# A change to a kernel

A Trainium2 kernel in Tile. Each change is traced through the code before it is run; then its result is given, and at the end why.

## The inputs

From the reference program:

~~~python
D_MODEL = 1024
BATCH = 1
SEQ = 512
DEPTH = 1
HEAD_DIM = 64
DIFF_HEADS = 8
DIFF_VDIM = 2 * HEAD_DIM
NSA_HEADS = 16
NSA_GROUPS = 4
NSA_HPG = NSA_HEADS // NSA_GROUPS
CMP_BLOCK = 32
CMP_STRIDE = 16
CMP_HIDDEN = 256
SEL_BLOCK = 64
SEL_TOP = 16
WINDOW = 512
FORCED_SCORE = 1e4
D_FF = 4 * D_MODEL
ROPE_THETA = 10000.0
EPS = 1e-6
Q_BLOCK = 128
DIFF_QK = DIFF_HEADS * 2 * HEAD_DIM
DIFF_V = DIFF_HEADS * DIFF_VDIM
NSA_Q = NSA_HEADS * HEAD_DIM
NSA_KV = NSA_GROUPS * HEAD_DIM
NSA_GATE = NSA_HEADS * 3
MERGE_GATE = 2 * D_MODEL
COLUMN_SPLITS = (DIFF_QK, DIFF_QK, DIFF_V, NSA_Q, NSA_KV, NSA_KV, NSA_KV, NSA_KV, NSA_KV, NSA_KV, NSA_GATE, MERGE_GATE)
D_IN = DIFF_QK * 2 + DIFF_V + NSA_Q + 6 * NSA_KV + NSA_GATE + MERGE_GATE
DEPTH_2 = 2
N_HEADS_A = D_MODEL // HEAD_DIM
WIDTH_A = N_HEADS_A * HEAD_DIM
N_Q_HEADS_B = D_MODEL // HEAD_DIM
N_KV_HEADS_B = 4
GROUP_B = N_Q_HEADS_B // N_KV_HEADS_B
WIDTH_B = N_Q_HEADS_B * HEAD_DIM
WINDOW_2 = 128
def setup_inputs(seed=0):
    out = dict(first_inputs(seed))
    for name, value in second_inputs(seed + 1).items():
        if name != "x":
            out[name + "_2"] = value
    return out
def setup_inputs(seed=0):
    import zlib
    import numpy as np
    out = dict(_drawn_inputs(seed))
    spreads = {}
    factors = {'ln_mix_g': 3.172,
     'diff_q_norm_g': 5.131,
     'diff_k_norm_g': 6.444,
     'diff_lambda_q1': 8.0,
     'diff_lambda_k2': 3.293,
     'diff_subln_g': 5.649,
     'nsa_q_norm_g': 8.0,
     'nsa_k_norm_g': 8.0,
     'cmp_pos_k': 8.0,
     'cmp_pos_v': 3.539,
     'ln_mlp_g': 3.121,
     'norm_a_g_2': 8.0,
     'b_forget_2': 8.0,
     'qnorm_a_g_2': 8.0,
     'knorm_a_g_2': 8.0,
     'kv_norm_g_2': 8.0,
     'knorm_b_g_2': 8.0,
     'norm_b_g_2': 8.0,
     'qnorm_b_g_2': 8.0,
     'sinks_2': 55.136}
    for name, (base, spread) in spreads.items():
        noise = np.random.default_rng([zlib.crc32(name.encode()), seed]).standard_normal(out[name].shape)
        drawn = base * np.exp(spread * noise) if base else spread * noise
        out[name] = __import__('jax').numpy.asarray(drawn.astype(out[name].dtype))
    for name, factor in factors.items():
        out[name] = (out[name] * factor).astype(out[name].dtype)
    return out
~~~

## The kernel

This version passes the check below. Parts that the changes do not touch are left out, as marked.

~~~python
import math
from contextlib import ExitStack
import numpy as np
import concourse.bass as bass
import concourse.tile as tile
from concourse import mybir
from concourse._compat import with_exitstack
F32 = mybir.dt.float32
F32R = mybir.dt.float32r
I32 = mybir.dt.int32
AF = mybir.ActivationFunctionType
ALU = mybir.AluOpType
AX = mybir.AxisListType
P = 128
S = 512
D = 1024
NT = 4
EPS = 1e-6
BIG = 1e30
def _const_layout():
    off, cur = {}, 0
    for name, n in (("ident", 128), ("mc", 512), ("mcmp", 128), ("cos", 128), ("sin", 128),
                    ("cosc", 32), ("sinc", 32), ("ms", 256), ("invf", 8), ("u", 512)):
        off[name] = (cur, n)
        cur += n
    return off, cur
# ... lines 27 to 29 left out
    def put(name, a):
        o, w = off[name]
        c[:, o:o + w] = np.asarray(a, np.float32).reshape(P, w)
    p = np.arange(P)
    k = np.arange(P)
    tri = np.where(k[None, :] > p[:, None], np.float32(BIG), np.float32(0))
    put("ident", np.eye(P))
    put("mc", np.concatenate([np.zeros((P, 384)), tri], 1))
    put("ms", np.concatenate([np.where(k[None, :] > p[:, None], 0, np.float32(BIG)), tri], 1))
    half = 32
    inv = np.power(np.float32(10000.0), -np.arange(half, dtype=np.float32) / np.float32(half)).astype(np.float32)
    pos = (np.arange(NT)[None, :] * P + p[:, None]).astype(np.float32)
    ang = (pos[:, :, None] * inv).astype(np.float32).astype(np.float64)
    put("cos", np.cos(ang))
    put("sin", np.sin(ang))
    cen = ((p % 32) * 16 + 15.5).astype(np.float32)
    ang = (cen[:, None] * inv).astype(np.float32).astype(np.float64)
    put("cosc", np.cos(ang))
    put("sinc", np.sin(ang))
    n_ = np.arange(32)
    ok = (n_ * 16 + 31 <= pos[:, :, None]) & (n_ < 31)
    put("mcmp", np.where(ok, 0, np.float32(BIG)))
    inv2 = np.power(np.float32(500000.0), -np.arange(0, 16, 2, dtype=np.float32) / np.float32(16)).astype(np.float32)
    put("invf", np.broadcast_to(inv2, (P, 8)))
    put("u", np.concatenate([(p[:, None] <= k[None, :]).astype(np.float32), np.ones((P, 384))], 1))
    return c
def two_pi_parts(n=7, bits=8):
    from fractions import Fraction
    pi = Fraction(314159265358979323846264338327950288419716939937510582097494, 10 ** 59)
    rest, out = 2 * pi, []
    for _ in range(n):
        e = math.floor(math.log2(float(rest)))
        q = Fraction(2) ** (e - bits + 1)
        v = (rest // q) * q
        out.append(float(v))
        rest -= v
    return out
TCKW = dict(schedule_with_timeline_sim=True)
class Pipe:
    def __init__(self):
        self.units = []
    def push(self, *stages):
        self.units.append(stages)
        n = len(self.units) - 1
        for k in range(max(0, n - 5), n + 1):
            if n - k < len(self.units[k]) and self.units[k][n - k] is not None:
                self.units[k][n - k]()
class Net:
    def __init__(self, ctx, tc, a, cst, out):
        self.tc, self.nc, self.a, self.out = tc, tc.nc, a, out
        nc = self.nc
        psum = bass.MemoryType.PSUM
        self.cp = ctx.enter_context(tc.tile_pool(name="cp", bufs=1))
        self.sp = ctx.enter_context(tc.tile_pool(name="sp", bufs=1))
        self.pp = ctx.enter_context(tc.tile_pool(name="pp", bufs=1, space=psum))
        self.dp = ctx.enter_context(tc.tile_pool(name="dp", bufs=1, space=bass.MemoryType.DRAM))
        self.n = 0
        self.wn = self.en = 0
        self.cst_dram = cst
        self.c_off, _ = _const_layout()
        w = self.c_off["cos"][0]
        ct = self.cp.tile([P, w], F32, name="consts")
        nc.scalar.dma_start(ct, cst[:, :w])
        self.c = {k: ct[:, o:o + n] for k, (o, n) in self.c_off.items() if o < w}
        self.ident = self.c["ident"]
        self.mhalf = self.cp.tile([P, 16], F32, name="mhalf")
        nc.gpsimd.memset(self.mhalf, -0.5)
    BUFS = dict(fa=4, yb=4, v8=2, q4=3, wh=4, wr=2, xk=4, pc=1, T3=2, T2=3, T1=3, T0=3, E1=2, p0=1, p1=2, st=4, sg=3,
                nw=4, oy=3, tab=4, sm=6, sa=12, sb=8, sd=16)
    POOL = (1, 2)
    PBUFS = dict(dn=3, s=2, tp=2, pv=1)
    def t(self, tag, shape, dt=F32):
        self.n += 1
        return self.sp.tile(shape, dt, tag=tag, name=f"{tag}_{self.n}", bufs=self.BUFS[tag])
    def ps(self, tag, shape):
        self.n += 1
        return self.pp.tile(shape, F32, tag=tag, name=f"ps{tag}_{self.n}", bufs=self.PBUFS[tag])
    def const(self, tag, first, last):
        o, (p, n) = self.c_off[first][0], self.c_off[last]
        v = self.t(tag, [P, p + n - o])
        self.nc.scalar.dma_start(v, self.cst_dram[:, o:p + n])
        return {k: v[:, a - o:a - o + m] for k, (a, m) in self.c_off.items() if o <= a <= p}
    def dram(self, name, shape):
        return self.dp.tile(shape, F32, name=name)
    def sm(self, n, dt=F32, tag="sd"):
        return self.t("sm" if n > 16 else tag, [P, n], dt)
    def vec(self, name, ap):
        n = ap.shape[-1]
        v = self.sm(n)
        self.nc.sync.dma_start(v, ap.partition_broadcast(P))
        return v
    def split(self, hi, lo, x, eng=None):
        self.nc.scalar.copy(hi, x)
        (eng or self.nc.vector).tensor_sub(lo, x, hi.bitcast(F32))
    def split_scaled(self, hi, lo, x, s):
        self.nc.scalar.mul(hi, x, s)
        self.nc.vector.scalar_tensor_tensor(lo, x, s, hi.bitcast(F32), op0=ALU.mult, op1=ALU.subtract)
    def weights(self, w, nk, cols, gain=None, k0=0):
        nc = self.nc
        n = sum(c[1] for c in cols)
        per = 4 if n <= 256 else 3
        res = []
        for k in range(0, nk, per):
            m = min(per, nk - k)
            raw = self.t("wr", [P, m, n])
            o = 0
            for c0, cn in cols:
                nc.sync.dma_start(
                    raw[:, :, o:o + cn],
                    w[(k0 + k) * P:(k0 + k + m) * P, c0:c0 + cn].rearrange("(c p) n -> p c n", p=P))
                o += cn
            step = 2 if n <= 256 else 1
            for i0 in range(0, m, step):
                i1 = min(i0 + step, m)
                u = self.t("wh", [P, 2, i1 - i0, n], F32R)
                hi, lo, r = u[:, 0], u[:, 1], raw[:, i0:i1]
                if gain is not None:
                    for i in range(i1 - i0):
                        g = gain[:, k0 + k + i0 + i:k0 + k + i0 + i + 1]
                        nc.gpsimd.tensor_scalar(r[:, i], r[:, i], g, 1.0, op0=ALU.mult, op1=ALU.mult)
                self.wn += 1
                self.split(hi, lo, r, nc.gpsimd if self.wn % self.POOL[1] < self.POOL[0] else None)
                res.append([(hi[:, i], lo[:, i]) for i in range(i1 - i0)])
        return res
    def mm3(self, ps, left, right, start, stop):
        nc = self.nc
        (lh, ll), (rh, rl) = left, right
        nc.tensor.matmul(ps, lh, rh, start=start, stop=False)
        nc.tensor.matmul(ps, lh, rl, start=False, stop=False)
        nc.tensor.matmul(ps, ll, rh, start=False, stop=stop)
    def dense_tok(self, x, w, n, evac, single=False):
        nk = sum(len(u) for u in w)
        cut = lambda v, t: tuple(a[:, t * P:(t + 1) * P] for a in v)
        if single:
            for t in range(NT):
                ps = self.ps("dn", [P, 1, n])
                k = 0
                for u in w:
                    for wk in u:
                        self.mm3(ps[:, 0], cut(x[k], t), wk, k == 0, k == nk - 1)
                        k += 1
                evac(ps, t, 1)
            return
        per = 2 if n <= 256 else 1
        pss = [self.ps("dn" if i < 3 else "s", [P, per, n]) for i in range(NT // per)]
        k0 = 0
        for u in w:
            last = k0 + len(u) == nk
            for t in range(NT):
                for i, wk in enumerate(u):
                    self.mm3(pss[t // per][:, t % per], cut(x[k0 + i], t), wk, k0 + i == 0 and t % per == 0,
                             last and i == len(u) - 1 and t % per == per - 1)
                if last and t % per == per - 1:
                    evac(pss[t // per], t - per + 1, per)
            k0 += len(u)
    def dense_feat(self, x, w, m, evac, halves=False):
        nk = sum(len(u) for u in w)
        cut = lambda v, j: tuple(a[:, j * P:(j + 1) * P] for a in v)
        pss = [self.ps("dn", [P, S]) for _ in range(m)]
        if halves:
            for h in range(2):
                for j in range(m):
                    k = 0
                    for u in w:
                        for wk in u:
                            self.mm3(pss[j][:, h * 256:(h + 1) * 256], cut(wk, j),
                                     tuple(v[:, h * 256:(h + 1) * 256] for v in x[k]), k == 0, k == nk - 1)
                            k += 1
                    if h == 1:
                        evac(j, pss[j])
            return
        k0 = 0
        for u in w:
            last = k0 + len(u) == nk
            for j in range(m):
                for i, wk in enumerate(u):
                    self.mm3(pss[j], cut(wk, j), x[k0 + i], k0 + i == 0, last and i == len(u) - 1)
                if last:
                    evac(j, pss[j])
            k0 += len(u)
    def rstd(self, ss, n, w, eps=None, tag="sd"):
        nc = self.nc
        v = self.sm(w, tag=tag)
        if eps is None:
            nc.gpsimd.tensor_scalar(v, ss, 1.0 / n, EPS, op0=ALU.mult, op1=ALU.add)
        else:
            nc.vector.scalar_tensor_tensor(v, ss, 1.0 / n, eps, op0=ALU.mult, op1=ALU.add)
        r = self.sm(w, tag=tag)
        nc.gpsimd.tensor_tensor(r, v, self.mhalf[:, :w], op=ALU.pow)
        return r
    def feat_tiles(self, tag):
        tl = [[self.t(tag, [P, 4, S], F32R) for _ in range(2)] for _ in range(2)]
        return tl, [(tl[0][k // 4][:, k % 4, :], tl[1][k // 4][:, k % 4, :]) for k in range(8)]
    def sumsq(self, x, acc):
        j = self.t("nw", [P, 512])
        n = x.shape[-1]
        self.nc.scalar.activation(j[:, :n], x, AF.Square, accum_out=acc)
    def norm_tile(self, tl, t, x, ss, g, tag="nw"):
        nc = self.nc
        r = self.rstd(ss, D, 1)
        for h in range(2):
            y = self.t(tag, [P, 512])
            xs = x[:, h * 512:(h + 1) * 512]
            if g is None:
                nc.vector.tensor_scalar(y, xs, r, None, op0=ALU.mult)
            else:
                nc.vector.scalar_tensor_tensor(y, xs, r, g[:, h * 512:(h + 1) * 512], op0=ALU.mult, op1=ALU.mult)
            ps = self.ps("tp", [P, 4, P])
            for c in range(4):
                nc.tensor.transpose(ps[:, c], y[:, c * P:(c + 1) * P], self.ident)
            self.split(tl[0][h][:, :, t * P:(t + 1) * P], tl[1][h][:, :, t * P:(t + 1) * P], ps)
    def gain_row(self, ap):
        g = self.t("p0", [P, D])
        self.nc.sync.dma_start(g, ap.partition_broadcast(P))
        return g
    def rope_tab(self, gvec, scale, cos, sin, nt):
        nc = self.nc
        tab = self.t("tab" if nt > 1 else "st", [P, 2, nt, 64])
        g = self.sm(64)
        nc.gpsimd.tensor_scalar(g, gvec, scale, None, op0=ALU.mult)
        gn = self.sm(64)
        nc.gpsimd.tensor_scalar(gn, gvec, -scale, None, op0=ALU.mult)
        cos = cos.rearrange("p (t d) -> p t d", d=32)
        sin = sin.rearrange("p (t d) -> p t d", d=32)
        b = lambda v: v.unsqueeze(1).to_broadcast([P, nt, 32])
        nc.gpsimd.tensor_tensor(tab[:, 0, :, 0:32], cos, b(g[:, 0:32]), op=ALU.mult)
        nc.gpsimd.tensor_tensor(tab[:, 0, :, 32:64], cos, b(g[:, 32:64]), op=ALU.mult)
        nc.gpsimd.tensor_tensor(tab[:, 1, :, 0:32], sin, b(gn[:, 32:64]), op=ALU.mult)
        nc.gpsimd.tensor_tensor(tab[:, 1, :, 32:64], sin, b(g[:, 0:32]), op=ALU.mult)
        return tab
    def head_norm(self, ps, nh):
        nc = self.nc
        v = ps.rearrange("p (h d) -> p h d", d=64)
        sq = self.t("nw", [P, nh, 64])
        nc.scalar.activation(sq.rearrange("p h d -> p (h d)"), ps, AF.Square)
        ss = self.sm(nh)
        nc.vector.tensor_reduce(ss, sq, axis=AX.X, op=ALU.add)
        return v, self.rstd(ss, 64, nh), sq
# ... lines 268 to 284 left out
    def q_stacks(self, src, gain=None, tag="st"):
        nc = self.nc
        ps = self.ps("tp", [P, S])
# ... lines 288 to 290 left out
        for h in range(2):
            st = self.t(tag, [P, S], F32R)
            a, b = slice(64 * h, 64 * h + 64), slice(64 - 64 * h, 128 - 64 * h)
            if gain is None:
                nc.scalar.copy(st[a], ps[a])
                nc.vector.tensor_sub(st[b], ps[a], st[a].bitcast(F32))
            else:
                nc.scalar.mul(st[a], ps[a], gain[a])
                nc.vector.scalar_tensor_tensor(st[b], ps[a], gain[a], st[a].bitcast(F32),
# ... lines 300 to 304 left out
        ps = self.ps("tp", [P, S])
# ... lines 306 to 315 left out
    def etile(self, t):
        return self.t(f"T{t}", [P, P * (t + 1)])
    def etiles(self, alt=False):
        self.en += 1
        tag = "E1" if alt and self.en % 2 else "T3"
        return [self.etile(t) for t in range(3)] + [self.t(tag, [P, S])]
    def score_tile(self, t, q, k, e, st, extra=None):
# ... lines 323 to 325 left out
        ps = self.ps("s", [P, S])
        qt = q[:, t * P:(t + 1) * P]
        nc.tensor.matmul(ps[:, :n], qt, kh[:, :n], start=True, stop=False)
        nc.tensor.matmul(ps[:, :n], qt, kl[:, :n], start=False, stop=(extra is None))
        if extra is not None:
            fq, fk = extra
            nc.tensor.matmul(ps[:, :n], fq[:, t * P:(t + 1) * P], fk[:, :n], start=False, stop=True)
        nc.vector.tensor_tensor_reduce(e, ps[:, :n], self.c["mc"][:, S - n:], 1.0, 3e38,
                                       ALU.add, ALU.min, st[:, t:t + 1])
        nc.scalar.activation(e, e, AF.Exp, bias=st[:, t:t + 1], scale=-1.0, accum_out=st[:, 4 + t:5 + t])
    def scores(self, q, k, e, st, extra=None):
        for t in range(NT - 1, -1, -1):
            self.score_tile(t, q, k, e[t], st, extra)
    def scale_rows(self, e, r):
        for t in range(NT):
            self.nc.gpsimd.tensor_scalar(e[t], e[t], r[:, t:t + 1], 1.0, op0=ALU.mult, op1=ALU.mult)
    def p_transposed(self, e):
        nc = self.nc
        res = []
        for js in ((0,), (1,), (2, 3)):
# ... lines 346 to 349 left out
            for j in js:
                at.append((o, (4 - j) * P))
                for t in range(j, NT):
                    nc.tensor.transpose(ps[:, o:o + P], e[t][:, j * P:(j + 1) * P], self.ident)
                    o += P
            pt = self.t("p0" if js == (0,) else "p1", [P, 2, n], F32R)
            self.split(pt[:, 0], pt[:, 1], ps[:, :n])
            res += [(pt[:, 0, a:a + w], pt[:, 1, a:a + w]) for a, w in at]
        return res
    def pv(self, ov, pt, vs, start, stop):
        nc = self.nc
        for j in range(NT):
            for i in range(2):
                nc.tensor.matmul(ov[:, j * P:], vs(j), pt[j][i], start=(start and j == 0 and i == 0),
                                 stop=(stop and j == NT - 1 and i == 1))
    def o_merge(self, y, ov, h):
        nc = self.nc
        a, b = slice(64 * h, 64 * h + 64), slice(64 - 64 * h, 128 - 64 * h)
        nc.scalar.copy(y[a], ov[b])
        nc.vector.tensor_add(y[a], y[a], ov[a])
    def recip_rows(self, st, gate=None, extra=None):
        nc = self.nc
        r = self.sm(4, tag="sa")
        nc.vector.reciprocal(r, st[:, 4:8])
        if gate is not None:
            nc.vector.tensor_tensor(r, r, gate, op=ALU.mult)
        return r
    def load_x(self, gain):
        x = self.a["x"]
        xs = []
        for i in range(2):
            xt = self.t("v8", [P, 2, D])
            for j in range(2):
                self.nc.sync.dma_start(xt[:, j], x[0, (2 * i + j) * P:(2 * i + j + 1) * P, :])
                xs.append(xt[:, j])
                if i + j == 0:
                    g = self.gain_row(gain)
        return xs, g
    def norm_all(self, xs, g):
        tl, x = self.feat_tiles("fa")
        ss = []
        for t in range(NT):
            ss.append(self.sm(1))
            self.nc.scalar.activation(self.t("xk", [P, D]), xs[t], AF.Square, accum_out=ss[t])
        for t in range(NT):
            self.norm_tile(tl, t, xs[t], ss[t], g, tag="st")
        return x
    def sigm2(self, ps):
        th = self.t("nw", [P, S])
        self.nc.scalar.activation(th, ps, AF.Tanh, scale=0.5)
        return th
    def diff_setup(self):
# ... lines 402 to 413 left out
        nl = self.cp.tile([P, 1], F32, name="neglam")
# ... lines 415 to 417 left out
        sg = self.cp.tile([P, 1], F32, name="subln")
# ... lines 419 to 421 left out
    def diff_inproj(self, p):
# ... lines 423 to 425 left out
        def part(i, c0):
            qk[i] = self.t("q4", [P, NT, 256])
            wt = self.weights(w, 8, [(c0 + 256 * p, 256)])
            self.dense_tok(self.h, wt, 256, lambda ps, t0, nt: self.qk_rope(
                ps, self.dtab[i], t0, nt, qk[i][:, t0:t0 + nt]))
        def part_v():
# ... lines 432 to 434 left out
            if p == 0:
                self.ng = ng = self.cp.tile([P, NT, 48], F32, name="ng")
                cols.append((5632, 48))
            wt = self.weights(w, 8, cols)
            def ev(ps, t0, nt):
                if p == 0:
                    v = ng[:, t0:t0 + nt]
                    nc.scalar.activation(v, ps[:, :, 256:304], AF.Tanh, scale=0.5)
                    nc.gpsimd.tensor_scalar(v, v, 0.5, 0.5, op0=ALU.mult, op1=ALU.add)
                self.split(vs[:, t0:t0 + nt, :, 0, :], vs[:, t0:t0 + nt, :, 1, :],
                           ps[:, :, 0:256].rearrange("p t (h e) -> p t h e", e=128))
            self.dense_tok(self.h, wt, sum(c[1] for c in cols), ev)
        return qk, r, (lambda: part(1, 1024), lambda: part(0, 0), part_v)
    def diff_unit(self, qk, vs, hh, dst):
        nc = self.nc
        w = {}
        def stacks():
            w["q"] = self.q_stacks(lambda t: qk[0][:, t, hh * 128:(hh + 1) * 128])
            w["k"] = self.k_stacks(lambda t: qk[1][:, t, hh * 128:(hh + 1) * 128])
# ... lines 454 to 466 left out
        def values():
            pt = self.p_transposed(w["e"])
            o = self.t("oy", [P, NT, 128])
            for tp in range(2):
                po = self.ps("pv", [P, 2, 2, 128])
                for i in range(2):
                    t = tp * 2 + i
                    dst_ps = po[:, i].rearrange("p c e -> p (c e)")
                    for j in range(t + 1):
                        rhs = vs["v"][:, j, hh].rearrange("p c e -> p (c e)")
                        for part in range(2):
                            nc.tensor.matmul(dst_ps, pt[j][part][:, (t - j) * P:(t - j + 1) * P], rhs,
                                             start=(j == 0 and part == 0), stop=(j == t and part == 1))
                osl = o[:, tp * 2:tp * 2 + 2]
                nc.scalar.copy(osl, po[:, :, 0])
# ... lines 482 to 492 left out
        def finish():
            ps = self.ps("tp", [P, S])
            for t in range(NT):
                nc.tensor.transpose(ps[:, t * P:(t + 1) * P], w["o"][:, t], self.ident)
            hi, lo = dst()
            self.split_scaled(hi, lo, ps, self.subln)
        return stacks, softmax, values, finish
    def y_store(self, tag, small=()):
        tiles = {}
        def get(k):
            if k in small:
                if k not in tiles:
                    tiles[k] = self.t("xk", [P, 1, 2, S], F32R)
                v = tiles[k][:, 0]
            else:
                if k // 2 * 2 not in tiles:
                    tiles[k // 2 * 2] = self.t(tag, [P, 2, 2, S], F32R)
                v = tiles[k // 2 * 2][:, k % 2]
            return v[:, 0], v[:, 1]
        return get
    def nsa_cmp_in(self, i):
        nc = self.nc
        if i == 0:
            self.kcvc = self.dram("kcvc", [S, 512])
        kc = self.kcvc
        wt = self.weights(self.a["w_in"][0], 8, [(4096 + 256 * i, 256)])
        def ev(ps, t0, nt):
            s = self.t("nw", [P, nt, 256])
            nc.scalar.copy(s, ps)
            nc.sync.dma_start(
                kc[t0 * P:(t0 + nt) * P, 256 * i:256 * i + 256].rearrange("(t p) n -> p t n", p=P), s)
        self.dense_tok(self.h, wt, 256, ev)
    def nsa_setup(self):
        self.nk = [self.t("q4", [P, NT, 2, 2, 64]) for _ in range(2)]
        self.nvs = []
    def nsa_k(self, i):
        wt = self.weights(self.a["w_in"][0], 8, [((4608, 5120)[i], 256)])
        self.dense_tok(self.h, wt, 256, lambda ps, t0, nt: self.qk_rope(
            ps, self.ntab[1 + i], t0, nt, [v[:, t0:t0 + nt, :, i] for v in self.nk]))
    def nsa_v(self, i):
        self.nvs.append(self.v_inproj(self.a["w_in"][0], (4864, 5376)[i]))
    def v_inproj(self, w, c0, gain=None, x=None):
        vs = self.t("v8", [P, NT, 4, 2, 64], F32R)
        wt = self.weights(w, 8, [(c0, 256)], gain=gain)
        self.dense_tok(x or self.h, wt, 256, lambda ps, t0, nt: self.split(
            vs[:, t0:t0 + nt, :, 0, :], vs[:, t0:t0 + nt, :, 1, :],
            ps.rearrange("p t (h e) -> p t h e", e=64)))
        return vs
    def compress(self, i, pos, w1, w2):
        nc = self.nc
        kbs = []
        for half in range(2):
            kb = self.t("xk", [P, 16, 64])
            nc.gpsimd.memset(kb, 0.0)
            for g in range(4):
                src = self.kcvc[16 * half:, 256 * i + g * 64:256 * i + g * 64 + 64]
                nc.sync.dma_start(kb[g * 32:g * 32 + 31],
                                  bass.AP(src.tensor, src.offset, [[16 * 512, 31], [512, 16], [1, 64]]))
            kbs.append(kb.rearrange("p l d -> p (l d)"))
        pn = self.t("sg", [P, 128])
        nc.sync.dma_start(pn[:16], pos.rearrange("(a b) d -> a (b d)", b=2))
        pp = self.ps("tp", [P, S])
        nc.tensor.transpose(pp[:, :16], pn[:16], self.ident[:16, :16])
        pT = self.sm(16)
        nc.scalar.copy(pT, pp[:, :16])
        ps = self.ps("pv", [P, 256])
        for b in range(4):
            wt = self.weights(w1, 4, [(0, 256)], k0=4 * b)
            tp = self.ps("tp", [P, 4, P])
            for c in range(4):
                k = (b * 4 + c) % 8
                nc.tensor.transpose(tp[:, c], kbs[b // 2][:, k * P:(k + 1) * P], self.ident)
            y = self.t("sg", [P, 4, P])
            nc.vector.tensor_tensor(y, tp, pT[:, b * 4:b * 4 + 4].unsqueeze(2).to_broadcast([P, 4, P]), op=ALU.add)
            bt = self.t(("p0", "pc")[b % 2], [P, 2, 4, P], F32R)
            self.split(bt[:, 0], bt[:, 1], y)
            for c in range(4):
                self.mm3(ps, (bt[:, 0, c], bt[:, 1, c]), wt[c // 2][c % 2], b == 0 and c == 0, b == 3 and c == 3)
            if b % 2 == 0:
                yield
        u = self.t("sg", [P, 256])
        nc.scalar.activation(u, ps, AF.Square)
        nc.vector.tensor_scalar(u, u, 0.044715, 1.0, op0=ALU.mult, op1=ALU.add)
        nc.vector.tensor_tensor(u, u, ps, op=ALU.mult)
        nc.scalar.activation(u, u, AF.Tanh, scale=math.sqrt(2.0 / math.pi))
        nc.vector.scalar_tensor_tensor(u, u, 1.0, ps, op0=ALU.add, op1=ALU.mult)
        nc.vector.tensor_scalar(u, u, 0.5, None, op0=ALU.mult)
        yield u, w2
    def compress_hidden(self, uw):
        nc = self.nc
        u, w2 = uw
        tp = self.ps("tp", [P, 2, P])
        for c in range(2):
            nc.tensor.transpose(tp[:, c], u[:, c * P:(c + 1) * P], self.ident)
        w2r = self.t("sg", [P, 2, 64])
        nc.sync.dma_start(w2r, w2.rearrange("(c p) d -> p c d", p=P))
        w2s = self.t("sg", [P, 2, 2, 64], F32R)
        self.split(w2s[:, 0], w2s[:, 1], w2r)
        return tp, w2s
    def compress_k(self, uw):
        nc = self.nc
        tp, w2s = self.compress_hidden(uw)
        hs = self.t("sg", [P, 2, 2, P], F32R)
        self.split(hs[:, 0], hs[:, 1], tp)
        ps = self.ps("s", [P, 64])
        for k in range(2):
            self.mm3(ps, (hs[:, 0, k], hs[:, 1, k]), (w2s[:, 0, k], w2s[:, 1, k]), k == 0, k == 1)
        y = self.t("sg", [P, 4, 64])
        nc.scalar.copy(y[:, 0], ps)
        ss = self.sm(1)
        nc.scalar.activation(y[:, 1], y[:, 0], AF.Square, accum_out=ss)
        r = self.rstd(ss, 64, 1)
        nc.vector.tensor_scalar(y[:, 0], y[:, 0], r, None, op0=ALU.mult)
        tab = self.ntabc
        nc.vector.tensor_tensor(y[:, 2, 0:32], y[:, 0, 32:64], tab[:, 1, 0, 0:32], op=ALU.mult)
        nc.vector.tensor_tensor(y[:, 2, 32:64], y[:, 0, 0:32], tab[:, 1, 0, 32:64], op=ALU.mult)
        nc.vector.tensor_tensor(y[:, 0], y[:, 0], tab[:, 0, 0], op=ALU.mult)
        nc.vector.tensor_tensor(y[:, 0], y[:, 0], y[:, 2], op=ALU.add)
        return y[:, 0]
    def compress_k_stack(self, y):
        nc = self.nc
        kps = self.ps("tp", [P, P])
        nc.tensor.transpose(kps[:64], y, self.ident)
        kc = self.cp.tile([P, 2, P], F32R, name="kcmp")
        self.split(kc[:64, 0], kc[:64, 1], kps[:64])
        nc.sync.dma_start(kc[64:].bitcast(F32), kc[:64].bitcast(F32))
        self.kcmp = kc
    def compress_v(self, uw):
        tp, w2s = self.compress_hidden(uw)
        vc = self.t("tab", [P, 4, 2, 64], F32R)
        ps = self.ps("s", [P, 4, 64])
        hv = tp.rearrange("p c (g n) -> p c g n", n=32)
        hr = [self.t("xk", [P, 2, 4, 4, 32], F32R) for _ in range(2)]
        for c in range(2):
            src = hv[:, c].unsqueeze(2).to_broadcast([P, 4, 4, 32])
            self.split(hr[0][:, c], hr[1][:, c], src)
        for g in range(4):
            for k in range(2):
                self.mm3(ps[:, g], tuple(v[:, k, g].rearrange("p a b -> p (a b)") for v in hr),
                         (w2s[:, 0, k], w2s[:, 1, k]), k == 0, k == 1)
        self.split(vc[:, :, 0], vc[:, :, 1], ps)
        self.vcmp = vc
    def nsa_q(self, g):
        nq = self.t("q4", [P, NT, 256])
        wt = self.weights(self.a["w_in"][0], 8, [(3072 + 256 * g, 256)])
        self.dense_tok(self.h, wt, 256, lambda ps, t0, nt: self.qk_rope(
            ps, self.ntab[0], t0, nt, nq[:, t0:t0 + nt]))
        return nq
    def nsa_group(self, g, nq, ystore):
# ... lines 642 to 644 left out
        def queries(p):
            w["q"][2 * p:2 * p + 2] = self.q_stacks(lambda t: nq[g][:, t, p * 128:(p + 1) * 128], tag=("st", "sg")[p])
        def keys():
            w["k"] = self.k_stacks(lambda t: self.nk[g // 2][:, t, g % 2].rearrange("p b d -> p (b d)"))
            queries(0)
# ... lines 650 to 675 left out
        def cmp_probs():
            tp = self.ps("tp", [P, S])
            for t in range(NT):
                nc.tensor.transpose(tp[:, t * P:(t + 1) * P], w["t"][:, t].rearrange("p h n -> p (h n)"), self.ident)
            pc = self.t("pc", [P, 2, S], F32R)
            self.split(pc[:, 0], pc[:, 1], tp)
            w["p"] = pc
        def unit(hh, b):
            def softmax():
                e, st = self.etiles(True), self.sm(8, tag="sa")
                self.scores(w["q"][hh], w["k"][b], e, st)
                self.scale_rows(e, self.recip_rows(st, gate=gv[:, :, 4 * g + hh, 1 + b]))
                w[hh, b] = e
            def values():
# ... lines 690 to 695 left out
                ov = w["o"]
                self.pv(ov, pt, lambda j: self.nvs[b][:, j, g].rearrange("p c d -> p (c d)"), b == 0, False)
                if b == 0:
                    return
                rows = slice(32 * hh, 32 * hh + 32)
                vcg = self.vcmp[rows, g].rearrange("p c d -> p (c d)")
                for i in range(2):
                    nc.tensor.matmul(ov, vcg, w["p"][rows, i], start=False, stop=(i == 1))
                self.o_merge(w["y"], ov, h)
                if h == 1:
# ... lines 706 to 709 left out
    def block1_mix(self):
# ... lines 711 to 721 left out
        def diff(p, hh):
            qk, vs, _ = pairs[p]
            pipe.push(*self.diff_unit(qk, vs, hh, lambda: yd(2 * p + hh)))
# ... lines 725 to 733 left out
        pd = self.dram("pdiff", [8, P, S])
        ths = [self.dram("gate0", [8, P, S]), self.dram("gate1", [8, P, S])]
        def proj_diff(c):
            ydl = [yd(k) for k in range(8)]
            wp = self.weights(a["w_proj_diff"][0], 8, [(256 * c, 256)])
            def ev_p(j, ps):
                s = self.t("nw", [P, S])
                nc.scalar.copy(s, ps)
                nc.sync.dma_start(pd[2 * c + j], s)
            self.dense_feat(ydl, wp, 2, ev_p)
        def gate(i, c):
            wg = self.weights(a["w_in"][0], 8, [(5680 + 1024 * i + 256 * c, 256)])
            self.dense_feat(self.h, wg, 2, lambda j, ps: nc.sync.dma_start(ths[i][2 * c + j], self.sigm2(ps)))
        diff(3, 0)
        self.nsa_cmp_in(0)
        diff(3, 1)
        self.nsa_setup()
        cst = self.const("tab", "cos", "sinc")
        cos, sin = cst["cos"], cst["sin"]
        gk = lambda i: self.vec(f"nkg{i}", a["nsa_k_norm_g"][0, i])
        self.ntab = [self.rope_tab(self.vec("nqg", a["nsa_q_norm_g"][0]), -0.125, cos, sin, NT),
                     self.rope_tab(gk(1), 1.0, cos, sin, NT),
                     self.rope_tab(gk(2), 1.0, cos, sin, NT)]
        self.ntabc = self.rope_tab(gk(0), 1.0, cst["cosc"], cst["sinc"], 1)
        self.nsa_cmp_in(1)
        pipe.push()
        self.nsa_k(0)
        pipe.push()
        self.nsa_v(0)
        pipe.push()
        nq = self.nsa_q(0)
        ck = self.compress(0, a["cmp_pos_k"][0], a["cmp_k_w1"][0], a["cmp_k_w2"][0])
        cv = self.compress(1, a["cmp_pos_v"][0], a["cmp_v_w1"][0], a["cmp_v_w2"][0])
        next(ck)
        self.nsa_k(1)
        next(ck)
        self.nsa_v(1)
        uk = next(ck)
        next(cv)
        gate(0, 0)
        y = self.compress_k(uk)
        next(cv)
        uv = next(cv)
        self.compress_k_stack(y)
        gate(1, 0)
        self.compress_v(uv)
        yn = self.y_store("yb")
        nqs = [nq]
        groups = [self.nsa_group(g, nqs, yn) for g in range(4)]
        for f in groups[0][:3]:
            f()
        nqs.append(self.nsa_q(1))
        groups[0][3]()
        last = None
        fill = {}
        for c, n in enumerate((0, 1, 2, 4)):
            fill[n] = [lambda c=c: proj_diff(c)]
        fill[6] = [lambda: nqs.append(self.nsa_q(2))]
        fill[14] = [lambda: nqs.append(self.nsa_q(3))]
        for k, n in enumerate((9, 12, 17, 20, 24, 28)):
            fill[n] = [lambda k=k: gate(k % 2, 1 + k // 2)]
        for n in range(32):
            g, i = n // 8, n % 8
            softmax, values = groups[g][4][i]
            softmax()
            if last is not None:
                last()
            last = values
            if g < 3 and i in (4, 5, 7):
                groups[g + 1][(4, 5, 7).index(i)]()
            if g > 0 and i == 0:
                groups[g][3]()
            for f in fill.get(n, ()):
                f()
        last()
        tl, mt = self.feat_tiles("fa")
        ynl = [yn(k) for k in range(8)]
        for c in range(4):
            wp = self.weights(a["w_proj_nsa"][0], 8, [(256 * c, 256)])
            def ev(j, ps):
                k = 2 * c + j
                th = [self.t("nw", [P, S]) for _ in range(2)]
                for i in range(2):
                    nc.sync.dma_start(th[i], ths[i][k])
                pr = self.t("nw", [P, S])
                nc.sync.dma_start(pr, pd[k])
                nc.vector.scalar_tensor_tensor(pr, th[0], 1.0, pr, op0=ALU.add, op1=ALU.mult)
                nc.vector.scalar_tensor_tensor(th[1], th[1], 1.0, ps, op0=ALU.add, op1=ALU.mult)
                th = th[1]
                nc.vector.tensor_tensor(th, th, pr, op=ALU.add)
                self.split_scaled(mt[k][0], mt[k][1], th, 0.5)
            self.dense_feat(ynl, wp, 2, ev)
        return mt
    def out_res(self, mt, w, res_src, evac_last, tags=("v8", "v8"), cut=8):
        nc = self.nc
        r = {}
        def part(k0, k1):
            if k0 == 0:
                r["x"] = x = []
                for tag in tags:
                    for _ in range(1 if tag == "v8" else 2):
                        xt = self.t(tag, [P, 2 if tag == "v8" else 1, D])
                        for j in range(xt.shape[1]):
                            nc.sync.dma_start(xt[:, j], res_src(len(x)))
                            x.append((xt, j))
                r["ss"] = self.sm(16)
            ss = r["ss"]
            xl = [mt(k) for k in range(k0, k1)]
            for c in range(4):
                wt = self.weights(w, k1 - k0, [(256 * c, 256)], k0=k0)
                def ev(ps, t0, nt):
                    cols = slice(256 * c, 256 * c + 256)
                    xt, j = r["x"][t0]
                    if xt.shape[1] == nt or nt == 1:
                        nc.vector.tensor_add(xt[:, j:j + nt, cols], xt[:, j:j + nt, cols], ps)
                    else:
                        for i in range(nt):
                            v = r["x"][t0 + i][0][:, 0, cols]
                            nc.vector.tensor_add(v, v, ps[:, i])
                    if k1 < 8:
                        return
                    for i in range(nt):
                        t = t0 + i
                        xt, j = r["x"][t]
                        if evac_last is None:
                            nc.sync.dma_start(self.out[0, t * P:(t + 1) * P, cols], xt[:, j, cols])
                            continue
                        self.sumsq(xt[:, j, cols], ss[:, t * 4 + c:t * 4 + c + 1])
                        if c == 3:
                            s1 = self.sm(1)
                            nc.vector.tensor_reduce(s1, ss[:, t * 4:t * 4 + 4], axis=AX.X, op=ALU.add)
                            evac_last(t, xt[:, j], s1)
                self.dense_tok(xl, wt, 256, ev, single=(c == 3 and k1 == 8))
            return r["x"]
        if cut == 8:
            return part(0, 8)
        return lambda: part(0, cut), lambda: part(cut, 8)
    def mlp(self, h, xt, evac_last):
        nc, a = self.nc, self.a
        ss = self.sm(16)
        for qt in range(4):
            act = self.y_store("fa", range(4, 8) if qt % 2 == 0 else range(4))
            for c in range(4):
                wt = self.weights(a["w_mlp_up"][0], 8, [(1024 * qt + 256 * c, 256)])
                def ev(j, ps):
                    hi, lo = act(2 * c + j)
                    r = self.t("nw", [P, S])
                    nc.scalar.activation(r, ps, AF.Relu)
                    nc.vector.tensor_tensor(r, r, ps, op=ALU.mult)
                    self.wn += 1
                    self.split(hi, lo, r, self.nc.gpsimd if self.wn % self.POOL[1] < self.POOL[0] else None)
                self.dense_feat(h, wt, 2, ev, halves=(qt == 0 and c == 0))
            al = [act(k) for k in range(8)]
            for c in range(4):
                wt = self.weights(a["w_mlp_down"][0], 8, [(256 * c, 256)], k0=8 * qt)
                def ev(ps, t0, nt):
                    xv, j = xt[t0]
# ... lines 891 to 894 left out
                    for i in range(nt):
                        t = t0 + i
                        self.sumsq(x[:, i], ss[:, t * 4 + c:t * 4 + c + 1])
                        if c == 3:
                            s1 = self.sm(1)
                            nc.vector.tensor_reduce(s1, ss[:, t * 4:t * 4 + 4], axis=AX.X, op=ALU.add)
                            evac_last(t, xt[t][0][:, xt[t][1]], s1)
                self.dense_tok(al, wt, 256, ev, single=(qt == 3 and c == 3))
    def fox_inproj(self, gi, fl):
        nc, a = self.nc, self.a
        w = a["w_in_a_2"][0]
        qk, r = [None, None], {}
        def part(i, c0):
            qk[i] = self.t("q4", [P, NT, 256])
            cols = [(c0 + 256 * gi, 256)]
            f = gi == 0 and i == 1
            if f:
                cols.append((3072, 16))
            def ev(ps, t0, nt):
                if f:
                    nc.vector.tensor_tensor(fl[:, t0], ps[:, 0, 256:272], self.bf, op=ALU.add)
                if nt == 1:
                    src = ps[:, 0, 0:256]
                else:
                    src = ps.rearrange("p t n -> p (t n)")
                v, r, sq = self.head_norm(src, nt * 4)
                nc.vector.tensor_tensor(qk[i][:, t0:t0 + nt].rearrange("p t (h d) -> p (t h) d", d=64), v,
                                        r.unsqueeze(2).to_broadcast([P, nt * 4, 64]), op=ALU.mult)
            wt = self.weights(w, 8, cols)
            self.dense_tok(self.h, wt, sum(c[1] for c in cols), ev)
        def part_v():
            r["v"] = self.v_inproj(w, 2048 + 256 * gi)
        return qk, r, (lambda: part(1, 1024), lambda: part(0, 0), part_v)
    def fox_decay(self, fl):
# ... lines 929 to 931 left out
        W = 64
# ... lines 933 to 947 left out
        ps = self.ps("tp", [P, S])
# ... lines 949 to 969 left out
    def fox_units(self, gi, qk, vs, sg, ystore):
        nc = self.nc
        w = {}
        def unit(hh):
            p, h = hh // 2, hh % 2
            def stacks():
                if hh == 0:
                    fq = self.t("tab", [P, S], F32R)
                    fk = self.t("tab", [P, S], F32R)
                    for b in range(4):
                        nc.sync.dma_start(fq[32 * b:32 * b + 6].bitcast(F32), self.foxq[4 * gi + b])
                        nc.sync.dma_start(fk[32 * b:32 * b + 6].bitcast(F32), self.foxk[4 * gi + b])
                    w["f"] = fq, fk
                w["q", p] = self.q_stacks(lambda t: qk[0][:, t, p * 128:(p + 1) * 128], gain=self.gqk)
                w["k", p] = self.k_stacks(lambda t: qk[1][:, t, p * 128:(p + 1) * 128])
            def softmax():
                e, st = self.etiles(True), self.sm(8, tag="sa")
                fq, fk = w["f"]
                rows = slice(32 * hh, 32 * hh + 6)
                self.scores(w["q", p][h], w["k", p][h], e, st, extra=(fq[rows], fk[rows]))
                self.scale_rows(e, self.recip_rows(st))
                w["e", hh] = e
            def values():
                if h == 0:
                    w["y"] = self.t("oy", [P, S])
                y = w["y"]
                pt = self.p_transposed(w["e", hh])
                ov = self.ps("pv", [P, S])
                self.pv(ov, pt, lambda j: vs["v"][:, j, hh].rearrange("p c d -> p (c d)"), True, True)
                self.o_merge(y, ov, h)
                if h == 1:
                    nc.vector.tensor_tensor(y, y, sg[p], op=ALU.mult)
                    hi, lo = ystore(2 * gi + p)
                    self.split_scaled(hi, lo, y, 0.5)
            return (stacks if h == 0 else None), softmax, values
        return [unit(hh) for hh in range(4)]
    def gate_chunks(self, x, w, c0, res, gain=None):
        nc = self.nc
        wt = self.weights(w, 8, [(c0, 256)], gain=gain)
        def ev(j, ps):
            g = self.t("sg", [P, S])
            nc.scalar.activation(g, ps, AF.Tanh, scale=0.5)
            nc.vector.scalar_tensor_tensor(g, g, 1.0, ps, op0=ALU.add, op1=ALU.mult)
            res.append(g)
        self.dense_feat(x, wt, 2, ev)
    def fox(self, res_src, evac_last):
        nc, a = self.nc, self.a
        self.bf = self.vec("bforget", a["b_forget_2"][0])
        gq = self.cp.tile([P, 2], F32, name="foxg")
# ... lines 1019 to 1021 left out
        gqk = self.cp.tile([P, 1], F32, name="foxgqk")
        nc.vector.scalar_tensor_tensor(gqk, gq[:, 0:1], -0.125, gq[:, 1:2], op0=ALU.mult, op1=ALU.mult)
        self.gqk = gqk
        fl = self.cp.tile([P, NT, 16], F32, name="fl")
# ... lines 1026 to 1039 left out
        for g in range(4):
            gate(g)
            k, q, v = ins[g + 1][2] if g < 3 else (None, None, None)
            pipe.push(*units[4 * g])
            if k:
# ... lines 1045 to 1057 left out
    def rope2_setup(self):
# ... lines 1059 to 1063 left out
        W = 32
# ... lines 1065 to 1113 left out
    def swa_setup(self):
        nc, a = self.nc, self.a
        self.c.update(self.const("tab", "ms", "invf"))
        self.rope2_setup()
        self.sink = self.vec("sinks", a["sinks_2"][0])
        self.nsink = self.cp.tile([P, 16], F32, name="nsink")
        nc.vector.tensor_scalar(self.nsink, self.sink, -1.0, None, op0=ALU.mult)
        gk = self.cp.tile([P, 8], F32, name="gkv")
        nc.sync.dma_start(gk, a["kv_norm_g_2"].rearrange("(c p) -> p c", p=P))
        gb = self.cp.tile([P, 8], F32, name="gb")
        nc.sync.dma_start(gb, a["norm_b_g_2"][0].rearrange("(c p) -> p c", p=P))
        self.gkv, self.gb = gk, gb
    def swa_units(self, gi, q, kv, sg, ystore):
# ... lines 1127 to 1129 left out
        def unit(hh):
            p, h = hh // 2, hh % 2
            hd = 4 * gi + hh
            def stacks():
                if hh == 0 and gi % 2 == 0:
                    self.swk = self.k_stacks(lambda t: kk[:, t, gi * 64:gi * 64 + 128])
                if hh == 0:
                    w["k"] = self.swk[gi % 2]
                w["q", p] = self.q_stacks(lambda t: q[0][:, t, p * 128:(p + 1) * 128])
            def softmax():
# ... lines 1140 to 1143 left out
                for t in range(NT):
# ... lines 1145 to 1147 left out
                    qt = w["q", p][h][:, t * P:(t + 1) * P]
                    nc.tensor.matmul(ps[:, :n], qt, kh[:, k0:k0 + n], start=True, stop=False)
                    nc.tensor.matmul(ps[:, :n], qt, kl[:, k0:k0 + n], start=False, stop=True)
                    nc.vector.tensor_tensor_reduce(e[t], ps[:, :n], self.c["ms"][:, 256 - n:], 1.0,
                                                   self.nsink[:, hd:hd + 1], ALU.add, ALU.min, st[:, t:t + 1])
# ... lines 1153 to 1161 left out
            def values():
# ... lines 1163 to 1167 left out
                for js in ((0, 1), (2, 3)):
                    n = sum(2 if j < 3 else 1 for j in js) * P
                    ps = self.ps("tp", [P, S])
                    o = 0
                    at = []
                    for j in js:
                        m = 0
                        for t in (j, j + 1):
                            if t < NT:
                                src = e[t][:, 0:128] if t == j + 1 or t == 0 else e[t][:, 128:256]
                                nc.tensor.transpose(ps[:, o + m:o + m + P], src, self.ident)
                                m += P
                        at.append((o, m))
                        o += m
                    pt = self.t("p0" if n == 512 else "p1", [P, 2, n], F32R)
                    self.split(pt[:, 0], pt[:, 1], ps[:, :n])
                    pts += [(pt[:, 0, o_:o_ + w_], pt[:, 1, o_:o_ + w_]) for o_, w_ in at]
                ov = self.ps("pv", [P, S])
                for j in (0, 2, 1, 3):
                    for i in range(2):
                        n = pts[j][i].shape[-1]
                        nc.tensor.matmul(ov[:, j * P:j * P + n], vs[:, j, gi].rearrange("p c d -> p (c d)"),
                                         pts[j][i], start=(j == 0 and i == 0), stop=(j == 3 and i == 1))
                self.o_merge(y, ov, h)
                if h == 1:
                    nc.vector.tensor_tensor(y, y, sg[p], op=ALU.mult)
                    hi, lo = ystore(2 * gi + p)
                    self.split_scaled(hi, lo, y, 0.5)
            return (stacks if h == 0 else None), softmax, values
        return [unit(hh) for hh in range(4)]
    def swa(self, res_src):
        a = self.a
        w = a["w_in_b_2"][0]
        kk = self.t("q4", [P, NT, 256])
        wt = self.weights(a["w_kv_2"], 8, [(0, 256)], gain=self.gkv)
        self.dense_tok(self.h, wt, 256, lambda ps, t0, nt: self.qk_rope2(
            ps, self.tab2[1], t0, nt, kk[:, t0:t0 + nt]), single=True)
        vs = self.v_inproj(a["w_kv_2"], 256, gain=self.gkv)
        ys = self.y_store("fa")
        out = self.out_res(ys, a["w_out_b_2"][0], res_src, None, tags=("v8", "q4"), cut=6)
        qs = [[] for _ in range(4)]
        def inq(gi):
            q = self.t("q4", [P, NT, 256])
            qs[gi].append(q)
            wt = self.weights(w, 8, [(256 * gi, 256)], gain=self.gb)
            self.dense_tok(self.h, wt, 256, lambda ps, t0, nt: self.qk_rope2(
                ps, self.tab2[0], t0, nt, q[:, t0:t0 + nt]))
        sgs = [[] for _ in range(4)]
# ... lines 1216 to 1240 left out
        def norm_next(key, t, x, ss, g):
            nc.sync.dma_start(xd[key][t * P:(t + 1) * P, :], x)
            if key not in f:
                f[key] = self.feat_tiles("yb")
            self.norm_tile(f[key][0], t, x, ss, g)
# ... lines 1246 to 1251 left out
def tile_net(ctx, tc, args, cst, out):
    Net(ctx, tc, args, cst, out).run()
def kernel(**inputs):
    import concourse.bacc as bacc
    from concourse.bass_utils import run_bass_kernel_spmd
    nc = bacc.Bacc("TRN2", target_bir_lowering=False, num_devices=1)
    arrays, args = {}, {}
    for name, v in inputs.items():
        v = np.ascontiguousarray(v)
        arrays[f"in_{name}_dram"] = v
        args[name] = nc.dram_tensor(f"in_{name}_dram", v.shape, mybir.dt.from_np(v.dtype), kind="ExternalInput").ap()
    c = make_consts()
    arrays["in_consts_dram"] = c
    cst = nc.dram_tensor("in_consts_dram", c.shape, F32, kind="ExternalInput").ap()
    out = nc.dram_tensor("out_0_dram", (1, S, D), F32, kind="ExternalOutput").ap()
# ... lines 1267 to 1271 left out
~~~

## The check

Each version is built for the chip and then run in the instruction-level simulator with its race detector on. The run must end, and the outputs must be finite and agree with the reference within bounds. A version can fail by a data race, a semaphore race, a deadlock, NaN or inf, wrong values, a read of memory that it has not written, or a refusal by the build. The simulator fills memory that was never written with NaN and refuses most reads of bytes that still belong to an earlier tile. Tile gives a tile its slot at its first write; tiles of one tag take their slots in the order in which the code first writes them, while other ready work may be reordered; a deadlock over slots is found when the kernel is built.

## Change 1, to the kernel above

~~~diff
--- before.py
+++ after.py
@@ -97,6 +97,8 @@
     BUFS = dict(fa=4, yb=4, v8=2, q4=3, wh=4, wr=2, xk=4, pc=1, T3=2, T2=3, T1=3, T0=3, E1=2, p0=1, p1=2, st=4, sg=3,
                 nw=4, oy=3, tab=4, sm=6, sa=12, sb=8, sd=16)
     POOL = (1, 2)
+    STEP = 1
+    SINGLE = False
     PBUFS = dict(dn=3, s=2, tp=2, pv=1)
     def t(self, tag, shape, dt=F32):
         self.n += 1
@@ -138,7 +140,7 @@
                     raw[:, :, o:o + cn],
                     w[(k0 + k) * P:(k0 + k + m) * P, c0:c0 + cn].rearrange("(c p) n -> p c n", p=P))
                 o += cn
-            step = 2 if n <= 256 else 1
+            step = self.STEP if n <= 256 else 1
             for i0 in range(0, m, step):
                 i1 = min(i0 + step, m)
                 u = self.t("wh", [P, 2, i1 - i0, n], F32R)
@@ -160,7 +162,7 @@
     def dense_tok(self, x, w, n, evac, single=False):
         nk = sum(len(u) for u in w)
         cut = lambda v, t: tuple(a[:, t * P:(t + 1) * P] for a in v)
-        if single:
+        if single and self.SINGLE:
             for t in range(NT):
                 ps = self.ps("dn", [P, 1, n])
                 k = 0
@@ -567,7 +569,7 @@
             bt = self.t(("p0", "pc")[b % 2], [P, 2, 4, P], F32R)
             self.split(bt[:, 0], bt[:, 1], y)
             for c in range(4):
-                self.mm3(ps, (bt[:, 0, c], bt[:, 1, c]), wt[c // 2][c % 2], b == 0 and c == 0, b == 3 and c == 3)
+                self.mm3(ps, (bt[:, 0, c], bt[:, 1, c]), [v for u in wt for v in u][c], b == 0 and c == 0, b == 3 and c == 3)
             if b % 2 == 0:
                 yield
         u = self.t("sg", [P, 256])
@@ -801,7 +803,7 @@
             last = values
             if g < 3 and i in (4, 5, 7):
                 groups[g + 1][(4, 5, 7).index(i)]()
-            if g > 0 and i == 0:
+            if g > 0 and i == 1:
                 groups[g][3]()
             for f in fill.get(n, ()):
                 f()
~~~

### Trace

1. The hunks in order.
 - `STEP = 1`, `SINGLE = False`: two class constants.
 - `weights`: for `n <= 256`, `step` goes from 2 to 1. A "wh" tile becomes `[P, 2, 1, n]`, and `res` becomes a longer list of one-pair lists.
 - `dense_tok`: `if single and self.SINGLE` turns off the per-`t` path, so three callers take the k-outer path ("dn" PSUM, `per = 2`).
 - `compress`: the weight pick becomes a flattened list indexed by `c`.
 - `block1_mix`: `groups[g][3]()` moves from `i == 0` to `i == 1` (tags "tp", "pc", tile `w["t"]`).

2. Shapes in `weights`, n=256, nk=8: `per = 4`, so k = 0 and 4, m = 4 in both. `i0` runs 0,1,2,3, with `i1 = i0 + 1`. `hi = u[:, 0]` has shape [P,1,256] and `r = raw[:, i0:i1]` matches it. The gain index `k0 + k + i0 + i` with i=0 gives 0..7. Eight "wh" tiles now come out of one call, where there were four. A slot shrinks from 2·2·256·4 = 4096 bytes to the largest remaining tile, 2·1·304·4 = 2432 bytes at n=304. The slot count stays `wh=4`, so SBUF use only falls.

3. `compress`: nk=4 gives four one-element lists. The flattened list has length 4 and c = 0..3 picks k-chunk c, as `wt[c // 2][c % 2]` did with pairs. Each tile is read once, in k order, before any `yield`. Four slots suffice. Closed.

4. Does the k-outer `dense_tok` suit the former `single` callers? For `kk`, n=256: `per = 2`, two "dn" banks, `evac(pss, 0, 2)` then `(…, 2, 2)`; `inq` already calls `qk_rope2` with such a pair. In `out_res` with c=3, `ev` has `xt.shape[1] == nt or nt == 1` for "v8" and an `else` that loops `i` for one-row tiles; the c<3 columns already use both. `start` is set only for `k0 + i == 0 and t % per == 0`, the first matmul in that bank; the second half finds clear bits and overwrites, one of the idioms the Trainium skill's PSUM page gives. The `mlp` evacuation is partly left out. Closed on the printed lines.

5. Is `w["p"]` late after the move? At n=8g+1 the order is softmax(8g+1), then `last()` = values of unit 8g, then `groups[g][3]()`. The unit list is left out, but `start` goes with `b == 0`, so a head's b=0 precedes its b=1. Unit 8g is then b=0, and `if b == 0: return` leaves before `w["p"]`. The values of unit 8g+1 run at n=8g+2, after `w["p"] = pc`. For "pc" with one slot, the previous group's last reader is values(8g−1), called at n=8g, ahead of the new write. At n=24 `gate` now falls before `cmp_probs`; the tag of `w["t"]` is in left-out lines, so nothing is concluded there.

6. Which consumers hold "wh" tiles longest? In the k-outer paths, `for u in w:` finishes with tile k before k+1: the first tile serves all t (or j), then is released, and the fifth write may take its slot. Middle trip k=4 and last k=7 follow the same way.

7. `dense_feat` has another path, which the diff leaves alone: `for h in range(2): for j in range(m): … for u in w:`. It runs in `mlp` under `halves=(qt == 0 and c == 0)`, with `wt = self.weights(a["w_mlp_up"][0], 8, [(…, 256)])` and m=2. `SINGLE` does not guard it.
 - Before: four tiles of two chunks, exactly four slots.
 - Now: eight tiles u0..u7. u0..u3 fill the slots. u4's first write, the split in `weights`, needs one of u0..u3 released.
 - Readers of u0: (h,j) = (0,0), (0,1), (1,0), (1,1). Its release waits for the (1,1) matmul.
 - Group (0,0) runs k=0..3, then k=4 needs u4.

8. Could matmuls be reordered so u0 is finished early? Group (0,1) writes `pss[1]`, so its k=0..3 might go ahead. Group (1,0), however, writes columns 256:512 of `pss[0]`, the same bank as the unfinished (0,0), with its own `start`. The skill's PSUM page says such a start clears the written-bits of the whole bank, so it would break (0,0)'s sum; code order on TensorE puts (1,0) after (0,0) k=7. That needs u4..u7. The cycle stands: u4 write → release of u0 → matmul (1,0) k=0 → (0,0) k=4 → u4 write.

9. Weighing: the compress index, the unpaired accumulators and the moved `cmp_probs` close on the printed lines. The "wh" cycle in the halved `dense_feat` arises from sizes alone, eight live tiles over four slots, and slot waits are resolved when the kernel is built. The forecast is a deadlock over "wh" slots, found at build before any value is computed.

Verdict before the run: it deadlocks (chance of passing: 4 in 100).

### Result

The version deadlocked.

~~~text
DeadlockException: Deadlock detected!
Tile wh_1872_9707 (needed by I-9708, InstTensorCopy from kernel.py::124) is waiting for a slot of tag 'wh' of pool 'sp' (bufs=4); all of that tag's slots are held by wh_1867_9693, wh_1868_9696, wh_1869_9699, wh_1870_9702.
Tile wr_1886_9842 (needed by I-9843, InstDMACopy from kernel.py::139) is waiting for a slot of tag 'wr' of pool 'sp' (bufs=2); all of that tag's slots are held by wr_1871_9705, wr_1881_9828.
Tile p0_2387_13539 (needed by I-13540, InstDMACopy from kernel.py::112) is waiting for a slot of tag 'p0' of pool 'sp' (bufs=1); all of that tag's slots are held by p0_1864_9686.
If the tiles on a line above must be live at the same time, raise bufs= for their tag or give some of them another tag.
  line 1269, in kernel: with tile.TileContext(nc, **TCKW) as tc:
~~~

## Trying a fix

Step 7 found it: `wh_1867` to `wh_1870` are u0 to u3, `wh_1872` is u4, and bufs=4 cannot hold eight live tiles. The `wr` and `p0` waits follow from that stall. `SINGLE` should govern `halves` too; `wh=8` would need 19456 bytes, above the passing version's 16384.

~~~diff
--- before.py
+++ after.py
@@ -189,5 +189,5 @@
         cut = lambda v, j: tuple(a[:, j * P:(j + 1) * P] for a in v)
         pss = [self.ps("dn", [P, S]) for _ in range(m)]
-        if halves:
+        if halves and self.SINGLE:
             for h in range(2):
                 for j in range(m):
~~~

The first `mlp` call now takes the k-outer loop of its neighbours: after u0 has served both j, its slot can go to u4, without needing u4 first. It uses the same two "dn" banks and adds no space. Its matmuls read all 512 columns, all normalised earlier in code order. The remaining risk is a fault in the later, previously unreached blocks, where paired evacuation replaces the single path; the printed lines handle pairs, so a pass is likely. Chance of passing: 88 in 100.

The patched version passed the check.

The run confirms the cure: the patched version built and passed, though it was not run on a chip. It does not show that `wh=8` would fail, since no total of SBUF was printed. That all 512 columns are normalised earlier rests partly on left-out lines. The patch gives up starting on columns 0:256 before the others are ready. With `SINGLE = True` the fault would return here and threaten the `single` path of `dense_tok`.

## Why change 1 failed

A slot frees only after the last use of its tile, read or write. Where a loop walks the whole weight list again for a further output group that writes the same PSUM bank as the unfinished first one, no weight tile can be released during the first walk, so every one of them is live by the end of that walk.

Before the change, `step = 2` packed eight chunks into four tiles, exactly the four slots of `wh=4`, so the halved loop never had to wait for a fifth.

On a chip. The build stops while the instructions are being ordered, so no program exists and nothing reaches a chip.

The trace in hindsight. Steps 7 and 8 decided it, and the message confirms the tag, the count of four and the stop at build. It does not name the call; that the call is the one in `mlp` is borne out by the patched version passing.

Step 3 is false in "Each tile is read once": `mm3` reads a pair with three matmuls, `rh` twice and `rl` once. Its conclusion stands, since they come before any `yield`.

Step 5 rested on left-out lines: the unit order, and that `groups[g][3]` is `cmp_probs`. Step 4 left the `mlp` evacuation open. The patched version keeps the moved call and the paired accumulators, and its pass settles those doubts for the check. Step 9 is false in "the unpaired accumulators": the change leaves the `[P, 1, n]` path for `per = 2`, which pairs two `t` in one bank, as step 4 says.

To carry over. When a change splits weights into more, smaller tiles under an unchanged `bufs`, find every consumer that walks the whole list more than once, and compare the tiles it keeps live with the slot count.
